# A change to a kernel

A Trainium2 kernel in raw Bass. Each change is traced through the code before it is run; then its result is given, and at the end why.

## The inputs

From the reference program:

~~~python
D_MODEL = 1024
BATCH = 1
SEQ = 256
DEPTH = 2
N_EVEN = (DEPTH + 1) // 2
N_ODD = DEPTH // 2
D_FF = 2816
NORM_EPS = 1e-6
BLOCK = 128
A_HEADS = 8
A_HEAD_DIM = 64
A_BRANCHES = ((128, 1), (512, 4), (2048, 16))
B_HEADS = 8
B_NOPE_DIM = 64
B_ROPE_DIM = 32
B_V_DIM = 64
B_Q_RANK = 256
B_KV_RANK = 128
ROPE_THETA = 10000.0
A_QKV = 3 * A_HEADS * A_HEAD_DIM
AB_IN = A_QKV + B_Q_RANK + B_KV_RANK + B_ROPE_DIM
AB_OUT = A_HEADS * A_HEAD_DIM + B_HEADS * B_V_DIM
C_HEADS = 16
C_HEAD_DIM = 64
C_IN = 3 * C_HEADS * C_HEAD_DIM
C_OUT = C_HEADS * C_HEAD_DIM
kernel_name = 'hybrid_dilated_mla_stickbreak_macaron'
_drawn_inputs = setup_inputs
def setup_inputs(seed: int = 0) -> dict:
    key = jax.random.key(seed)
    ks = jax.random.split(key, 16)
    f32 = jnp.float32
    def nrm(k, shape, fan_in):
        return jax.random.normal(k, shape, f32) * fan_in ** -0.5
    def gain(k, shape):
        return 1.0 + 0.02 * jax.random.normal(k, shape, f32)
    return {
        'x': jax.random.normal(ks[0], (BATCH, SEQ, D_MODEL), f32),
        'ffn_norm_g': gain(ks[1], (DEPTH, 2, D_MODEL)),
        'mix_norm_g': gain(ks[2], (DEPTH, D_MODEL)),
        'ffn_w_gate': nrm(ks[3], (DEPTH, 2, D_MODEL, D_FF), D_MODEL),
        'ffn_w_up': nrm(ks[4], (DEPTH, 2, D_MODEL, D_FF), D_MODEL),
        'ffn_w_down': nrm(ks[5], (DEPTH, 2, D_FF, D_MODEL), D_FF),
        'ab_w_in': nrm(ks[6], (N_EVEN, D_MODEL, AB_IN), D_MODEL),
        'mla_q_norm_g': gain(ks[7], (N_EVEN, B_Q_RANK)),
        'mla_w_uq': nrm(ks[8], (N_EVEN, B_Q_RANK, B_HEADS * (B_NOPE_DIM + B_ROPE_DIM)), B_Q_RANK),
        'mla_kv_norm_g': gain(ks[9], (N_EVEN, B_KV_RANK)),
        'mla_w_ukv': nrm(ks[10], (N_EVEN, B_KV_RANK, B_HEADS * (B_NOPE_DIM + B_V_DIM)), B_KV_RANK),
        'ab_w_out': nrm(ks[11], (N_EVEN, AB_OUT, D_MODEL), AB_OUT),
        'sb_w_in': nrm(ks[12], (N_ODD, D_MODEL, C_IN), D_MODEL),
        'sb_w_out': nrm(ks[13], (N_ODD, C_OUT, D_MODEL), C_OUT),
        'final_norm_g': gain(ks[14], (D_MODEL,)),
    }
def setup_inputs(seed=0):
    import zlib
    import numpy as np
    out = dict(_drawn_inputs(seed))
    spreads = {}
    factors = {'ffn_norm_g': 3.377,
     'mix_norm_g': 3.655,
     'mla_q_norm_g': 8.0,
     'mla_kv_norm_g': 8.0,
     'final_norm_g': 2.884}
    for name, (base, spread) in spreads.items():
        noise = np.random.default_rng([zlib.crc32(name.encode()), seed]).standard_normal(out[name].shape)
        drawn = base * np.exp(spread * noise) if base else spread * noise
        out[name] = __import__('jax').numpy.asarray(drawn.astype(out[name].dtype))
    for name, factor in factors.items():
        out[name] = (out[name] * factor).astype(out[name].dtype)
    return out
~~~

## The kernel

This version passes the check below. Parts that the changes do not touch are left out, as marked.

~~~python
import concourse.bass as bass
from concourse import mybir
from contextlib import ExitStack
P = 128
NEG = -1e30
def layout(D, F, SEQ):
    f, b, at_f, at_b = {}, {}, 0, 0
    for name, n in (("ident", P), ("neg_tri", P), ("neg_one", P), ("count", 3 * P),
                    ("cos", 2 * 9 * 16), ("sin", 2 * 9 * 16)):
        f[name] = (at_f, at_f + n)
        at_f += n
    for name, n in (("identb", P), ("slopes", 8 * P), ("dist", 3 * P), ("causal", 3 * P), ("strict", 3 * P)):
# ... lines 13 to 15 left out
def trunk_kernel(nc, x, ffn_norm_g, mix_norm_g, w_gate, w_up, w_down, ab_w_in, q_norm_g, w_uq, kv_norm_g,
# ... lines 17 to 19 left out
    _, SEQ, D = x.shape
    F = w_gate.shape[-1]
    EPS = 1e-6
    NT = SEQ // P
    KT = D // P
    HALF = D // 2
# ... lines 26 to 28 left out
    KS = ((0, 3), (3, 6), (6, 8))
    DH = 64
    H_A, H_B, H_C = 8, 8, 16
    QD, ROPE = 96, 32
    RQ, RKV = q_norm_g.shape[-1], kv_norm_g.shape[-1]
    LAT = RQ + RKV + ROPE
    A_QKV = 3 * H_A * DH
    PAIRS_A, PAIRS_C = H_A // 2, H_C // 2
    G_Q = 6 * KT
# ... lines 38 to 40 left out
    with ctx:
# ... lines 42 to 49 left out
        rows = sb("rows", [P, NT, D])
# ... lines 51 to 97 left out
        bank = [ctx.enter_context(nc.psum_tensor(f"bank{i}", [P, 512], fp32)) for i in range(8)]
# ... lines 99 to 113 left out
        s_used = [sem(f"weights_used{s}") for s in range(3)]
# ... lines 115 to 117 left out
        s_acc = sem("sublayer_summed")
# ... lines 119 to 121 left out
        s_rs = sem("rstd_ready")
# ... lines 123 to 128 left out
        s_gu = sem("gate_up_summed")
# ... lines 130 to 170 left out
        s_at = sem("weights_ready")
        s_oc = sem("stick_summed")
        s_oe = sem("stick_copied")
# ... lines 174 to 178 left out
        R_NORM = [(0, 0, 0)]
        for rounds in (FFN_ROUNDS, A_ROUNDS, FFN_ROUNDS, FFN_ROUNDS, C_ROUNDS, FFN_ROUNDS):
            R_NORM.append(tuple(a + b for a, b in zip(R_NORM[-1], rounds)))
        NORM_FFN, NORM_AB, NORM_C, NORM_END = [0, 2, 3, 5], 1, 4, 6
        R_FFN, R_AB, R_C = [R_NORM[n] for n in NORM_FFN], R_NORM[NORM_AB], R_NORM[NORM_C]
# ... lines 184 to 186 left out
        T_FFN, T_AB, T_AB_O, T_C, T_C_O = [0, 3, 4, 7], 1, 2, 5, 6
        WARM_UP = 4
        UP_BANKS = lambda c: (6, 7) if isinstance(c, int) and c == 0 else (0, 1)
        T_NORM = [0, 1, 3, 4, 5, 7]
# ... lines 191 to 196 left out
        def _(sp_):
            def load(slot, r, parts):
                if not (isinstance(r, int) and r == 0):
                    sp_.wait_ge(s_lo[slot], r)
                for dst, src in parts:
                    sp_.dma_start(dst, src).then_inc(s_raw[slot], 16)
            def load_up(f, c, slot):
                kt = slice(4 * slot, 4 * slot + 4)
                dst = raw[slot][:, :].rearrange("p (k b n) -> p k b n", k=4, b=2)
# ... lines 206 to 221 left out
            def load_block(w, R, r, col, n):
                src = w.rearrange("(k p) n -> p k n", p=P)
                for s, (a, b) in enumerate(KS):
                    dst = raw[s][:, 0:(b - a) * n].rearrange("p (k n) -> p k n", k=b - a)
                    load(s, R[s] + r, [(dst[:, 0:1, :], src[:, a:a + 1, bass.ds(col, n)]),
                                (dst[:, 1:, :], src[:, a + 1:b, bass.ds(col, n)])])
            def load_qk(w, R, r, j, width):
                src = w.rearrange("(k p) n -> p k n", p=P)
                for s, (a, b) in enumerate(KS):
                    dst = raw[s][:, 0:(b - a) * 2 * P].rearrange("p (k b n) -> p k b n", k=b - a, b=2)
# ... lines 232 to 263 left out
            for t in range(NT):
                sp_.wait_ge(s_y, t + 1)
                sp_.dma_start(out[0, t * P:(t + 1) * P, :], rows[:, t, :]).then_inc(s_out, 16)
            sp_.wait_ge(s_out, 16 * NT)
        @block.gpsimd
        def _(pool):
# ... lines 270 to 273 left out
            def root(n):
                pool.wait_ge(s_ms, n + 1)
                nc.gpsimd.tensor_tensor(rstd[:, :], ms[:, :], half_neg[:, 0:NT], ALU.pow).then_inc(s_rs, 1)
# ... lines 277 to 288 left out
            with pool.Fori(0, PAIRS_A - 1) as j:
                counted(j)
                pool.wait_ge(s_tq, j + 1)
                at = bass.ds(j * (2 * QD) + 2 * QD, 2 * QD)
# ... lines 293 to 299 stand in the diff
            A = nc.scalar.activation
            def split_hi(slot, r, n):
                act.wait_ge(s_raw[slot], r * 32 + 32)
                if not (isinstance(r, int) and r == 0):
                    act.wait_ge(s_used[slot], r)
                A(w_hi[slot][:, 0:n], raw[slot][:, 0:n], ACT.Copy).then_inc(s_hi[slot], 1)
            def squares(n):
                for t in range(NT):
# ... lines 308 to 315 left out
                    A(junk[:, :], xres[:, t, :], ACT.Square, accum_out=ss[:, t:t + 1]).then_inc(s_ss, 1)
            def transposed_hi(k, g0, tiles=range(KT)):
                for i in tiles:
                    if i % 2 == 0:
                        act.wait_ge(s_xt, 4 * k + i // 2 + 1)
                    if k + i == 0:
                        act.wait_ge(s_gc, 1)
                    src = bank[T_BANKS[k][i // 2]][:, (i % 2) * SEQ:(i % 2 + 1) * SEQ]
                    scale = 1.0 if g0 is None else g_col[:, g0 + i:g0 + i + 1]
                    A(t_hi[:, T_ORDER[k][i], :], src, ACT.Copy, scale=scale).then_inc(s_th, 1)
            def rstd_rows(n):
                act.wait_ge(s_rr, n)
                A(r_row[:, 0:SEQ], bank[7][:, 0:SEQ], ACT.Copy, scale=DH ** -0.5).then_inc(s_rc, 1)
# ... lines 329 to 345 stand in the diff
                        else:
                            act.wait_ge(s_used[1], c + (r0[1] + 1))
                        A(gate[:, t, :], bank[UP_BANKS(c)[t]][:, 0:CH], ACT.Silu, scale=rstd[:, t:t + 1]).then_inc(s_sg, 1)
                def hidden_hi(c, dst):
                    act.wait_ge(s_ht, c + (b + 1))
                    A(dst[:, 0:FT, :].rearrange("p k n -> p (k n)"), bank[2][:, :], ACT.Copy).then_inc(s_hh, 1)
                def body(c):
                    split_hi(0, c + r0[0], 2048)
# ... lines 354 to 358 left out
                with act.Fori(2, NCH) as c:
                    body(c)
                if n0:
                    split_hi(0, R_NORM[NORM_FFN[f] + 1][0], n0)
                silu(NCH - 1)
                split_hi(1, r0[1] + NCH, 2048)
                hidden_hi(NCH - 1, lt_hi)
            for a, src in ((0, ffn_norm_g.rearrange("l s (k p) -> (l s k) p", p=P)),
                           (4 * KT, mix_norm_g.rearrange("l (k p) -> (l k) p", p=P)),
# ... lines 368 to 381 stand in the diff
                for i, (a, n) in enumerate(((0, RQ), (RQ, RKV))):
                    act.wait_ge(s_ss, 2 * NT) if t + i == 0 else act.wait_ge(s_lss, 2 * t + i)
                    A(junk[:, 0:n], bank[t][:, a:a + n], ACT.Square, scale=rstd[:, t:t + 1],
                      accum_out=lat_ss[:, t, i:i + 1]).then_inc(s_lss, 1)
            for t in range(NT):
                A(q_b[:, t, 8 * QD + DH:9 * QD], bank[t][:, RQ + RKV:LAT], ACT.Copy, scale=rstd[:, t:t + 1]).then_inc(s_qb, 1)
            for s, (a, b) in enumerate(KS):
                split_hi(s, r[s] + 2, (b - a) * 2 * P)
            rstd_rows(1)
            act.wait_ge(s_lt, 1)
            for i in range(3):
                A(lt_hi[:, i, :], bank[2 + i // 2][:, (i % 2) * SEQ:(i % 2 + 1) * SEQ], ACT.Copy,
                  scale=g_col[:, G_Q + i:G_Q + i + 1]).then_inc(s_lth, 1)
            act.wait_ge(s_used[2], r[2] + 2)
            act.wait_ge(s_half, 3)
            for t in range(NT):
                A(v_a[:, t, :].rearrange("p (h d) -> p h d", d=DH + 1)[:, :, 0:DH],
                  bank[4 + t][:, :].rearrange("p (h d) -> p h d", d=DH), ACT.Copy, scale=rstd[:, t:t + 1]).then_inc(s_vc, 1)
# ... lines 400 to 402 left out
            act.wait_ge(s_used[2], r[2] + 4)
            for t in range(NT):
                for i in range(2):
                    A(v_b[:, t, i * 4 * (DH + 1):(i + 1) * 4 * (DH + 1)].rearrange("p (h d) -> p h d", d=DH + 1)[:, :, 0:DH],
                      bank[2 * t + i][:, :].rearrange("p (h d) -> p h d", d=2 * DH)[:, :, DH:2 * DH],
                      ACT.Copy).then_inc(s_vb, 1)
            split_hi(0, r[0] + 4, 3 * 2 * P)
            act.wait_ge(s_used[1], r[1] + 4)
            for t in range(NT):
                for i in range(2):
                    A(q_b[:, t, i * 4 * QD:(i + 1) * 4 * QD], bank[4 + 2 * t + i][:, 0:4 * QD], ACT.Copy,
                      scale=float(QD) ** -0.5).then_inc(s_qb, 1)
            def exps(n, e):
                act.wait_ge(s_mx, 2 * n + (e + 1))
                A(pr[e][:, 0:P], bank[e][:, 0:P], ACT.Exp, bias=nmax[:, e, 0:1])
                A(pr[e][:, P:], bank[e][:, P:3 * P], ACT.Exp, bias=nmax[:, e, 1:2]).then_inc(s_ex, 1)
            def mla_copied(j):
                act.wait_ge(s_tq, 1 + j)
                A(qk_b[0][0:QD, :], bank[5][0:QD, :], ACT.Copy).then_inc(s_qbt[0], 1)
            def probs_copied(n):
# ... lines 423 to 425 left out
                A(pt[0][:, :], bank[2][:, 0:3 * P], ACT.Copy).then_inc(s_pe[0], 1)
            def ab_pair(j, n0):
# ... lines 428 to 432 left out
                A(pt[0][:, :], bank[2][:, 0:3 * P], ACT.Copy).then_inc(s_pe[0], 1)
# ... lines 434 to 439 left out
            A(q_st[:, :, :], q_b[:, :, 0:2 * QD], ACT.Copy).then_inc(s_st, 1)
# ... lines 441 to 448 left out
            transposed_hi(T_AB_O, None, range(0, 2))
# ... lines 450 to 452 left out
            transposed_hi(T_AB_O, None, range(2, 4))
            split_out(0, 1)
            probs_copied(2 * j + 1)
            transposed_hi(T_AB_O, None, range(4, 6))
            split_out(1, 0)
# ... lines 458 to 469 stand in the diff
                split_hi(s, r[s] + 1, (b - a) * HALF)
            def v_half(n):
                act.wait_ge(s_used[2], r[2] + n + 1)
                for t in range(NT):
                    A(v_c[:, t, n * HALF:(n + 1) * HALF], bank[2 * n + t][:, :], ACT.Copy, scale=rstd[:, t:t + 1]).then_inc(s_vc, 1)
            act.wait_ge(s_rs, NORM_C + 1)
            v_half(0)
            split_hi(0, r[0] + 2, 3 * 2 * P)
# ... lines 478 to 482 left out
            def stick_logs(j, u):
                for e in range(2):
                    act.wait_ge(s_z, 2 * j + (e + 1))
                    A(sp_abs[e][:, :], bank[Z_BANKS[u][e]][:, 0:3 * P], ACT.Abs).then_inc(s_za, 1)
                for e in range(2):
                    act.wait_ge(s_za, 2 * j + (e + 1))
                    A(sp_exp[e][:, :], sp_abs[e][:, :], ACT.Exp, scale=-1.0).then_inc(s_ze, 1)
                for e in range(2):
                    act.wait_ge(s_ze, 2 * j + (e + 1))
                    A(sp_log[e][:, :], sp_exp[e][:, :], ACT.Ln, bias=1.0).then_inc(s_zl, 1)
            def stick_hi(j):
                for e in range(2):
                    act.wait_ge(s_sp, 2 * j + (e + 1))
                    A(sp_hi[e][:, :], sp[e][:, :], ACT.Copy).then_inc(s_sh, 1)
            def stick_exp(j, u):
                for e in range(2):
                    act.wait_ge(s_cs, 2 * j + (e + 1))
# ... lines 500 to 506 stand in the diff
            stick_logs(0, 0)
            stick_hi(0)
            with act.Fori(0, PAIRS_C // 2 - 1) as i:
                for u in range(2):
                    j = i * 2 + u
                    for s, (a, b) in enumerate(KS):
# ... lines 513 to 519 stand in the diff
                split_hi(s, r[s] + (2 + PAIRS_C), (b - a) * HALF)
# ... lines 521 to 534 stand in the diff
        @block.vector
        def _(dve):
            V = nc.vector
            def split_lo(slot, r, n):
                dve.wait_ge(s_hi[slot], r + 1)
                V.tensor_tensor(w_lo[slot][:, 0:n], raw[slot][:, 0:n], w_hi[slot][:, 0:n].bitcast(fp32),
                                ALU.subtract).then_inc(s_lo[slot], 1)
            def residual(n, scale, parts):
                for p in parts:
                    h, t = divmod(p, NT)
                    if n - 1 in NORM_FFN:
                        dve.wait_ge(s_acc, ACC_NORM[n - 1] + p + 1) if p < 3 else dve.wait_ge(s_used[1], R_NORM[n][1])
                    elif t == 0:
                        dve.wait_ge(s_acc, ACC_NORM[n - 1] + h + 1)
                    else:
                        dve.wait_ge(s_used[2], R_NORM[n][2] - 1 + h)
                    xs = xres[:, t, h * HALF:(h + 1) * HALF]
                    V.scalar_tensor_tensor(out=xs, in0=acc[t][h][:, :], scalar=scale, in1=xs,
                                           op0=ALU.mult, op1=ALU.add).then_inc(s_x, 1)
            def means(n):
                dve.wait_ge(s_ss, NT * n + NT)
                V.tensor_scalar(ms[:, :], ss[:, :], 1.0 / D, EPS, op0=ALU.mult, op1=ALU.add).then_inc(s_ms, 1)
            def rstd_columns(n):
                dve.wait_ge(s_rs, n + 1)
                V.tensor_copy(r_sq[:, :, :], rstd[:, :].unsqueeze(2).to_broadcast([P, NT, P])).then_inc(s_rb, 1)
            def qk_scaled(b, r, k, n):
                dve.wait_ge(s_used[2], r)
                if isinstance(n, int) and n == 0:
                    dve.wait_ge(s_rc, 2 * k)
                V.tensor_tensor(qk_t[:, :], bank[b][:, :], r_row[:, :], ALU.mult).then_inc(s_qkc, 1)
            def transposed_lo(k, g0, tiles=range(KT)):
                for i in tiles:
                    if i % 2 == 0:
                        dve.wait_ge(s_th, KT * k + i + 2)
                    src = bank[T_BANKS[k][i // 2]][:, (i % 2) * SEQ:(i % 2 + 1) * SEQ]
                    hi = t_hi[:, T_ORDER[k][i], :].bitcast(fp32)
                    if g0 is None:
                        V.tensor_tensor(t_lo[:, T_ORDER[k][i], :], src, hi, ALU.subtract).then_inc(s_tl, 1)
# ... lines 573 to 597 stand in the diff
                                               scalar=rstd[:, t:t + 1], in1=gate[:, t, :],
                                               op0=ALU.mult, op1=ALU.mult).then_inc(s_h, 1)
                def hidden_lo(c, hi, lo):
                    dve.wait_ge(s_hh, c + (b + 1))
                    hi, lo = (x[:, 0:FT, :].rearrange("p k n -> p (k n)") for x in (hi, lo))
                    V.tensor_tensor(lo, bank[2][:, :], hi.bitcast(fp32), ALU.subtract).then_inc(s_hl, 1)
                def body(c):
                    split_lo(0, c + r0[0], 2048)
                    hidden(c - 1)
                    split_lo(1, c + r0[1], 2048)
                    hidden_lo(c - 1, h_hi, h_lo)
                    split_lo(2, c + (r0[2] - 1), 2048)
# ... lines 610 to 629 stand in the diff
                V.tensor_scalar(lat_ms[:, :, i:i + 1], lat_ss[:, :, i:i + 1], 1.0 / n, EPS, op0=ALU.mult, op1=ALU.add).then_inc(s_lms, 1)
            dve.wait_ge(s_lrs, 1)
            dve.wait_ge(s_qb, 2)
            for t in range(NT):
                for i, (a, n) in enumerate(((0, RQ), (RQ, RKV))):
                    V.tensor_scalar(lat[:, t, a:a + n], bank[t][:, a:a + n], rstd[:, t:t + 1], lat_rstd[:, t, i:i + 1],
                                    op0=ALU.mult, op1=ALU.mult).then_inc(s_ln, 1)
            for s, (a, b) in enumerate(KS):
# ... lines 638 to 647 left out
            dve.wait_ge(s_used[2], r[2] + 4)
            for t in range(NT):
                for i in range(2):
                    dve.wait_ge(s_vb, 2 * t + i + 1)
                    V.tensor_copy(k_b[:, t, i * 4 * QD:(i + 1) * 4 * QD].rearrange("p (h d) -> p h d", d=QD)[:, :, 0:DH],
                                  bank[2 * t + i][:, :].rearrange("p (h d) -> p h d", d=2 * DH)[:, :, 0:DH]).then_inc(s_kb, 1)
# ... lines 654 to 659 left out
            for i, (u, w) in enumerate(((x1, cos), (x2, sin), (x1, sin), (x2, cos))):
                V.tensor_tensor(rot[i][:, :, :, :], u, w, ALU.mult).then_inc(s_rt, 1)
            dve.wait_ge(s_rt, 4)
            V.tensor_tensor(x1, rot[0][:, :, :, :], rot[1][:, :, :, :], ALU.subtract).then_inc(s_ro, 1)
            V.tensor_tensor(x2, rot[2][:, :, :, :], rot[3][:, :, :, :], ALU.add).then_inc(s_ro, 1)
            dve.wait_ge(s_ro, 2)
            kr = q9[:, :, 8:9, DH:QD].to_broadcast([P, NT, H_B, ROPE])
            V.tensor_copy(k_b[:, :, :].rearrange("p t (h d) -> p t h d", d=QD)[:, :, :, DH:QD], kr).then_inc(s_kr, 1)
            dve.wait_ge(s_kr, 1)
            V.tensor_copy(k_st[:, :, :], k_b[:, :, 0:2 * QD]).then_inc(s_st, 1)
            def maxima(n, e):
                dve.wait_ge(s_sc, 2 * n + (e + 1))
                V.tensor_reduce(nmax[:, e, 0:1], bank[e][:, 0:P], AX.X, ALU.max, negate=True)
                V.tensor_reduce(nmax[:, e, 1:2], bank[e][:, P:3 * P], AX.X, ALU.max, negate=True).then_inc(s_mx, 1)
            def outputs(n, col):
                dve.wait_ge(s_pv, n + 1)
                o = bank[7][:, 0:4 * (DH + 1)].rearrange("p (t h d) -> p t h d", t=NT, h=2)
                V.reciprocal(rden[:, :, :, :], o[:, :, :, DH:DH + 1]).then_inc(s_rd, 1)
                dve.wait_ge(s_rd, n + 1)
                V.tensor_tensor(rows[:, :, bass.ds(col, P)].rearrange("p t (h d) -> p t h d", h=2), o[:, :, :, 0:DH],
                                rden[:, :, :, :].to_broadcast([P, NT, 2, DH]), ALU.mult).then_inc(s_on, 1)
            def mla_copied(j):
                dve.wait_ge(s_tq, 1 + j)
                V.tensor_copy(qk_b[1][0:QD, :], bank[6][0:QD, :]).then_inc(s_qbt[1], 1)
            def probs_copied(n):
                dve.wait_ge(s_pt, 2 * n + 2)
                V.tensor_copy(pt[1][:, :], bank[3][:, 0:3 * P]).then_inc(s_pe[1], 1)
# ... lines 687 to 714 left out
            transposed_lo(T_AB_O, None, range(2, 4))
            split_out(0, 1)
            outputs(2 * j, j * P)
            probs_copied(2 * j + 1)
            transposed_lo(T_AB_O, None, range(4, 6))
            outputs(2 * j + 1, j * P + HALF)
            split_out(1, 0)
# ... lines 722 to 734 stand in the diff
                split_lo(s, r[s] + 1, (b - a) * HALF)
            rstd_columns(NORM_C)
            for s, (a, b) in enumerate(KS):
                split_lo(s, r[s] + 2, (b - a) * 2 * P)
            for name, dst in (("neg_tri", tri_r), ("neg_one", one_r)):
                V.tensor_copy(dst[:, :], tf(name)).then_inc(s_tri, 1)
            qk_scaled(4, r[2] + 3, 2, 0)
            def stick_softplus(j, u):
                for e in range(2):
                    dve.wait_ge(s_zl, 2 * j + (e + 1))
                    V.scalar_tensor_tensor(out=sp[e][:, :], in0=bank[Z_BANKS[u][e]][:, 0:3 * P], scalar=0.0, in1=sp_log[e][:, :],
                                           op0=ALU.max, op1=ALU.add).then_inc(s_sp, 1)
            def stick_lo(j):
                for e in range(2):
                    dve.wait_ge(s_sh, 2 * j + (e + 1))
                    V.tensor_tensor(sp_lo[e][:, :], sp[e][:, :], sp_hi[e][:, :].bitcast(fp32), ALU.subtract).then_inc(s_sl, 1)
            for s, (a, b) in enumerate(KS):
# ... lines 752 to 779 stand in the diff
            dve.wait_ge(s_gf, 16)
            dve.wait_ge(s_rs, NORM_END + 1)
            for t in range(NT):
                V.scalar_tensor_tensor(out=rows[:, t, :], in0=xres[:, t, :], scalar=rstd[:, t:t + 1], in1=g_fin[:, :],
                                       op0=ALU.mult, op1=ALU.mult).then_inc(s_y, 1)
        @block.tensor
        def _(pe):
            MM = nc.tensor.matmul
            pe.sem_inc(s_on, 1)
            pe.sem_inc(s_oe, 1)
            def mm3(dst, a_hi, a_lo, b_hi, b_lo, start, stop):
                MM(dst, a_hi, b_hi, start=start, stop=False)
                MM(dst, a_hi, b_lo, start=False, stop=False)
                return MM(dst, a_lo, b_hi, start=False, stop=stop)
            def transpose_bank(k, src, t, b):
                for i in (0, 1):
                    at, c = i * SEQ + t * P, T_ORDER[k][2 * b + i] * P
# ... lines 797 to 805 stand in the diff
            def rstd_transposed(k):
                pe.wait_ge(s_rb, k)
                for t in range(NT):
                    end = MM(bank[7][:, t * P:(t + 1) * P], r_sq[:, t, :], ident, start=t == 0, stop=t == 1,
# ... lines 810 to 816 stand in the diff
                    for i, k in enumerate(tiles):
                        if t == 0 and T_k is not None:
                            pe.wait_ge(s_tl, KT * T_k + T_ORDER[T_k].index(k) + 1)
                        hi, lo = (x[:, k, t * P:(t + 1) * P] for x in lhs)
                        for m, o in enumerate(outs):
                            c = (i * len(outs) + m) * n
                            end = mm3(o, hi, lo, w_hi[slot][:, c:c + n], w_lo[slot][:, c:c + n],
# ... lines 824 to 837 stand in the diff
                for k in range(a, b):
                    for i in range(2):
                        c = ((k - a) * 2 + i) * P
                        dst = bk[:, i * SEQ:(i + 1) * SEQ]
                        hi, lo = w_hi[slot][:, c:c + P], w_lo[slot][:, c:c + P]
                        MM(dst, hi, t_hi[:, k, :], start=k == 0 and i == 0, stop=False, skip_group_check=True)
                        MM(dst, hi, t_lo[:, k, :], start=False, stop=False, skip_group_check=True)
                        end = MM(dst, lo, t_hi[:, k, :], start=False, stop=k == KT - 1 and i == 1, skip_group_check=True)
                end.then_inc(s_used[slot], 1)
# ... lines 847 to 855 stand in the diff
                        for k in range(FT):
                            end = nc.tensor.transpose(bank[2][:, k * SEQ + t * P:k * SEQ + (t + 1) * P],
                                                      hid[:, t, k * P:(k + 1) * P], ident)
                    end.then_inc(s_ht, 1)
                def down_part(hidden, slot, t, h, first, last):
                    for k in range(FT):
                        hi, lo = (x[:, k, t * P:(t + 1) * P] for x in hidden)
                        at = slice((k * 2 + h) * HALF, (k * 2 + h + 1) * HALF)
# ... lines 864 to 866 left out
                def down(c, first, turn_next=False):
                    pe.wait_ge(s_hl, c + (b + 1))
                    pe.wait_ge(s_lo[2], c + (r0[2] + 1))
# ... lines 870 to 874 left out
                    end.then_inc(s_used[2], 1)
                def last_down(c):
                    pe.wait_ge(s_hl, c + (b + 1))
                    pe.wait_ge(s_lo[1], r0[1] + NCH + 1)
                    for p in range(4):
                        h, t = divmod(p, NT)
# ... lines 881 to 888 stand in the diff
                up(1, 1)
                down(0, True)
                with pe.Fori(2, NCH - 1) as c:
                    turn(c - 1)
                    up(c, 0)
                    up(c, 1)
# ... lines 895 to 901 left out
            for i in range(WARM_UP):
                MM(bank[6][:, :], v_a[:, 0, 0:P], v_a[:, 0, 0:HALF], start=True, stop=True)
            pe.wait_ge(s_id, 16)
            pe.wait_ge(s_gr, 4 * 16)
            nc.tensor.transpose(bank[7][:, 0:N_G], g_rows[0:N_G, :], ident[0:N_G, 0:N_G]).then_inc(s_gt, 1)
            for t in range(NT):
                pe.wait_ge(s_in[t], 16)
                for b in range(KT // 2):
# ... lines 910 to 916 stand in the diff
            for t in range(NT):
                for i in range(3):
                    end = nc.tensor.transpose(bank[2 + i // 2][:, (i % 2) * SEQ + t * P:(i % 2) * SEQ + (t + 1) * P],
                                              lat[:, t, i * P:(i + 1) * P], ident)
# ... lines 921 to 934 left out
            def scores_a(j):
                pe.wait_ge(s_qkc, j + 1)
                for e in range(2):
# ... lines 938 to 940 left out
                    MM(bank[e][:, P:3 * P], q[:, P:SEQ], k, start=False, stop=True, skip_group_check=True).then_inc(s_sc, 1)
            def scores_b(j):
                for e in range(2):
# ... lines 944 to 947 left out
                    MM(bank[e][:, P:3 * P], q[:, P:SEQ], k, start=False, stop=True, skip_group_check=True).then_inc(s_sc, 1)
# ... lines 949 to 952 left out
            def weigh(n, v, col):
# ... lines 954 to 956 left out
                for t in range(NT):
                    for e in range(2):
                        w = DH + 1
                        dst = bank[7][:, (2 * t + e) * w:(2 * t + e + 1) * w]
# ... lines 961 to 980 left out
            def ab_pair(j):
# ... lines 982 to 987 left out
                weigh(2 * j, v_a, j * (2 * (DH + 1)))
                turn_mla_probs(j)
                project_qk(2, j + (r[2] + 4), bank[4])
                weigh(2 * j + 1, v_b, j * (2 * (DH + 1)))
            pe.wait_ge(s_qb, 2 + 1)
            with pe.Fori(0, PAIRS_A - 1) as j:
                ab_pair(j)
            def turn_outputs(b):
# ... lines 996 to 1002 stand in the diff
            turn_outputs(0)
            turn_counted(j)
            scores_b(j)
            turn_outputs(1)
            weigh(2 * j, v_a, j * (2 * (DH + 1)))
            pe.wait_ge(s_tl, KT * T_AB_O + 3)
            part(0, 0)
# ... lines 1010 to 1012 left out
            def part_of_slot_1(tiles, there):
                pe.wait_ge(s_tl, KT * T_AB_O + there)
                for t in range(NT):
                    for k in tiles:
                        hi, lo = (x[:, k, t * P:(t + 1) * P] for x in T)
                        at = slice((k - KS[1][0]) * HALF, (k - KS[1][0] + 1) * HALF)
                        end = mm3(acc[t][0][:, :], hi, lo, w_hi[1][:, at], w_lo[1][:, at], False, False)
                return end
            pe.wait_ge(s_lo[1], r[1] + (4 + PAIRS_A))
# ... lines 1022 to 1038 stand in the diff
                    rstd_transposed(2)
            for s in range(3):
                project_qk(s, r[s] + 2, bank[4])
            pe.wait_ge(s_vc, 3 * NT)
            pe.wait_ge(s_tri, 2)
            def stick_z(j, u):
                pe.wait_ge(s_qkc, j + (PAIRS_A + 1))
# ... lines 1046 to 1062 left out
            def stick_weigh(j):
                pe.wait_ge(s_oe, j + 1)
                for e in range(2):
                    pe.wait_ge(s_at, 2 * j + (e + 1))
                    for t in range(NT):
                        dst = bank[5][:, (2 * t + e) * DH:(2 * t + e + 1) * DH]
                        for i in range(t + 1):
                            c = (t + i) * P
                            end = MM(dst, pr[e][:, c:c + P], v_c[:, i, bass.ds(j * P + e * DH, DH)],
                                     start=t == 0 and e == 0, stop=e == 1 and t == 1 and i == 1, skip_group_check=True)
                end.then_inc(s_oc, 1)
            stick_z(0, 0)
            for s in range(3):
                project_qk(s, r[s] + 3, bank[4])
            with pe.Fori(0, PAIRS_C // 2 - 1) as i:
                for u in range(2):
# ... lines 1079 to 1087 stand in the diff
                    for t in range(NT):
                        transpose_bank(T_C_O, rows, t, b)
            j = PAIRS_C - 2
# ... lines 1091 to 1110 stand in the diff
def tables(np):
    f, nf, b, nb = layout(1024, 2816, 256)
    tf, tb = np.zeros((P, nf), np.float32), np.zeros((P, nb), np.float32)
    row, col = np.arange(P)[:, None], np.arange(P)[None, :]
# ... lines 1115 to 1131 left out
        put(tf, f, name, np.repeat(fn(ang).reshape(2, P, 1, 16).transpose(1, 0, 2, 3), 9, axis=2))
# ... lines 1133 to 1149 left out
~~~

## The check

Each version is built for the chip and then run in the instruction-level simulator with its race detector on. The run must end, and the outputs must be finite and agree with the reference within bounds. A version can fail by a data race, a semaphore race, a deadlock, NaN or inf, wrong values, a read of memory that it has not written, or a refusal by the build. The simulator fills memory that was never written with NaN and refuses most reads of bytes that still belong to an earlier tile. The race detector takes semaphore waits and drains, with what follows from them, as order. Queue order serves between TensorE's matmuls and transposes, except in the row-tile case below; on another engine it does not order a compute instruction's write after an earlier compute instruction's read, whatever the distance. It also counts as data races, when nothing orders them, two engines on one PSUM bank and 32-partition quadrant, reads included; two matmuls from different row tiles of one tiling mode into one bank and quadrant; and two Pool instructions in which different Q7 cores both read or both write the same 16 partitions, the cores being counted from each operand's start partition. A wait on an engine's compute instruction covers its earlier compute instructions. Most reads of SBUF or PSUM bytes last written under another tensor's name are refused, padding included.

## Change 1, to the kernel above

~~~diff
--- before.py
+++ after.py
@@ -293,7 +293,7 @@
                 nc.gpsimd.tensor_copy(q_st[:, :, :], q_b[:, :, at]).then_inc(s_st, 1)
                 nc.gpsimd.tensor_copy(k_st[:, :, :], k_b[:, :, at]).then_inc(s_st, 1)
             counted(PAIRS_A - 1)
-            for n in (2, 3, 4, 5, 6):
+            for n in range(2, NORM_END + 1):
                 root(n)
         @block.scalar
         def _(act):
@@ -329,17 +329,17 @@
                 A(r_row[:, SEQ:], bank[7][:, 0:SEQ], ACT.Copy).then_inc(s_rc, 1)
             def ffn(f, n0):
                 r0, b = R_FFN[f], f * NCH
-                if f != 2:
-                    act.preload_act_table(ACT.Silu)
+                if f == 0:
                     split_hi(0, r0[0], 2048)
-                if f == 0:
                     act.wait_ge(s_gt, 1)
                     A(g_col[:, 0:N_G], bank[7][:, 0:N_G], ACT.Copy).then_inc(s_gc, 1)
-                transposed_hi(T_FFN[f], f * KT)
+                transposed_hi(T_FFN[f], f * KT, range(0, 4))
                 split_hi(1, r0[1], 2048)
+                transposed_hi(T_FFN[f], f * KT, range(4, 8))
                 squares(NORM_FFN[f])
-                act.wait_ge(s_rs, NORM_FFN[f] + 1)
                 def silu(c):
+                    if isinstance(c, int) and c == 0:
+                        act.wait_ge(s_rs, NORM_FFN[f] + 1)
                     for t in range(NT):
                         if t == 0:
                             act.wait_ge(s_gu, c + (b + 1))
@@ -368,14 +368,17 @@
                            (G_Q, q_norm_g.rearrange("l (k p) -> (l k) p", p=P)),
                            (G_KV, kv_norm_g.rearrange("l (k p) -> (l k) p", p=P))):
                 act.dma_start(g_rows[a:a + src.shape[0], :], src).then_inc(s_gr, 16)
+            act.preload_act_table(ACT.Silu)
             ffn(0, 3 * LAT)
             r = R_AB
-            transposed_hi(T_AB, 4 * KT)
+            transposed_hi(T_AB, 4 * KT, range(0, 4))
             split_hi(1, r[1], 3 * LAT)
+            transposed_hi(T_AB, 4 * KT, range(4, 8))
             split_hi(2, r[2], 2 * LAT)
+            split_hi(0, r[0] + 1, 3 * H_A * DH)
             squares(NORM_AB)
-            for s, (a, b) in enumerate(KS):
-                split_hi(s, r[s] + 1, (b - a) * H_A * DH)
+            split_hi(1, r[1] + 1, 3 * H_A * DH)
+            split_hi(2, r[2] + 1, 2 * H_A * DH)
             act.wait_ge(s_rs, NORM_AB + 1)
             act.wait_ge(s_used[2], r[2] + 1)
             for t in range(NT):
@@ -458,12 +461,15 @@
             split_out(0, 2)
             transposed_hi(T_AB_O, None, range(6, 8))
             split_out(1, 1)
+            act.preload_act_table(ACT.Silu)
+            split_hi(0, R_FFN[1][0], 2048)
             split_out(1, 2)
             ffn(1, 2048)
             ffn(2, 3 * HALF)
             r = R_C
-            transposed_hi(T_C, 5 * KT)
+            transposed_hi(T_C, 5 * KT, range(0, 4))
             split_hi(1, r[1], 3 * HALF)
+            transposed_hi(T_C, 5 * KT, range(4, 8))
             split_hi(2, r[2], 2 * HALF)
             squares(NORM_C)
             for s, (a, b) in enumerate(KS):
@@ -500,7 +506,7 @@
                     A(pr[e][:, :], bank[Z_BANKS[u][e]][:, 0:3 * P], ACT.Exp).then_inc(s_at, 1)
             def stick_copy(j):
                 act.wait_ge(s_oc, j + 1)
-                A(rows[:, :, bass.ds(j * P, P)], bank[5][:, 0:SEQ].rearrange("p (t n) -> p t n", t=NT),
+                A(rows[:, :, j * P:(j + 1) * P], bank[5][:, 0:SEQ].rearrange("p (t n) -> p t n", t=NT),
                   ACT.Copy).then_inc(s_oe, 1)
             for s, (a, b) in enumerate(KS):
                 split_hi(s, r[s] + 3, (b - a) * 2 * P)
@@ -513,7 +519,6 @@
                         split_hi(s, j + (r[s] + 4), (b - a) * 2 * P)
                     stick_exp(j, u)
                     stick_logs(j + 1, 1 - u)
-                    stick_copy(j)
                     stick_hi(j + 1)
             j = PAIRS_C - 2
             for s, (a, b) in enumerate(KS):
@@ -521,14 +526,17 @@
             stick_exp(j, 0)
             transposed_hi(T_C_O, None, range(0, 2))
             stick_logs(j + 1, 1)
+            transposed_hi(T_C_O, None, range(2, 4))
+            stick_hi(j + 1)
+            transposed_hi(T_C_O, None, range(4, 6))
             stick_copy(j)
-            stick_hi(j + 1)
-            transposed_hi(T_C_O, None, range(2, 6))
             stick_exp(j + 1, 1)
             split_hi(0, r[0] + (3 + PAIRS_C), 3 * HALF)
             stick_copy(j + 1)
             split_hi(1, r[1] + (3 + PAIRS_C), 3 * HALF)
             transposed_hi(T_C_O, None, range(6, 8))
+            act.preload_act_table(ACT.Silu)
+            split_hi(0, R_FFN[3][0], 2048)
             split_hi(2, r[2] + (3 + PAIRS_C), 2 * HALF)
             ffn(3, 0)
             squares(NORM_END)
@@ -573,25 +581,26 @@
                     else:
                         V.scalar_tensor_tensor(out=t_lo[:, i, :], in0=src, scalar=g_col[:, g0 + i:g0 + i + 1], in1=hi,
                                                op0=ALU.mult, op1=ALU.subtract).then_inc(s_tl, 1)
-            def normed(n, scale, g0):
-                residual(n, scale, (2,))
+            def normed(n, scale, g0, n1):
+                if n:
+                    residual(n, scale, (2,))
                 transposed_lo(T_NORM[n], g0, range(0, 2))
-                residual(n, scale, (3,))
-                transposed_lo(T_NORM[n], g0, range(2, 8))
+                if n:
+                    residual(n, scale, (3,))
+                transposed_lo(T_NORM[n], g0, range(2, 4))
+                split_lo(1, R_NORM[n][1], n1)
+                transposed_lo(T_NORM[n], g0, range(4, 8))
             def ffn(f, scale, n0):
                 r0, b, n = R_FFN[f], f * NCH, NORM_FFN[f]
-                if f:
+                if f == 0:
+                    split_lo(0, r0[0], 2048)
+                elif n - 1 in NORM_FFN:
                     residual(n, scale, (0, 1))
-                if f != 2:
-                    split_lo(0, r0[0], 2048)
-                if f:
-                    normed(n, scale, f * KT)
-                else:
-                    transposed_lo(T_FFN[f], f * KT)
-                split_lo(1, r0[1], 2048)
+                normed(n, scale, f * KT, 2048)
                 means(NORM_FFN[f])
-                dve.wait_ge(s_rs, NORM_FFN[f] + 1)
                 def hidden(c):
+                    if isinstance(c, int) and c == 0:
+                        dve.wait_ge(s_rs, NORM_FFN[f] + 1)
                     for t in range(NT):
                         dve.wait_ge(s_sg, (c + b) * NT + (t + 1))
                         V.scalar_tensor_tensor(out=hid[:, t, :], in0=bank[UP_BANKS(c)[t]][:, CH:2 * CH],
@@ -610,20 +619,20 @@
                 body(1)
                 with dve.Fori(2, NCH) as c:
                     body(c)
-                if n0:
-                    split_lo(0, R_NORM[n + 1][0], n0)
                 hidden(NCH - 1)
                 split_lo(1, r0[1] + NCH, 2048)
                 hidden_lo(NCH - 1, lt_hi, lt_lo)
+                if n0:
+                    split_lo(0, R_NORM[n + 1][0], n0)
             ffn(0, None, 3 * LAT)
             r = R_AB
             residual(NORM_AB, 0.5, (0, 1))
-            normed(NORM_AB, 0.5, 4 * KT)
-            split_lo(1, r[1], 3 * LAT)
+            normed(NORM_AB, 0.5, 4 * KT, 3 * LAT)
             split_lo(2, r[2], 2 * LAT)
+            split_lo(0, r[0] + 1, 3 * H_A * DH)
             means(NORM_AB)
-            for s, (a, b) in enumerate(KS):
-                split_lo(s, r[s] + 1, (b - a) * H_A * DH)
+            split_lo(1, r[1] + 1, 3 * H_A * DH)
+            split_lo(2, r[2] + 1, 2 * H_A * DH)
             rstd_columns(NORM_AB)
             dve.wait_ge(s_lss, 4)
             for i, n in enumerate((RQ, RKV)):
@@ -722,13 +731,14 @@
             split_out(0, 2)
             transposed_lo(T_AB_O, None, range(6, 8))
             split_out(1, 1)
+            residual(NORM_FFN[1], 1.0, (0, 1))
             split_out(1, 2)
+            split_lo(0, R_FFN[1][0], 2048)
             ffn(1, 1.0, 2048)
             ffn(2, 0.5, 3 * HALF)
             r = R_C
             residual(NORM_C, 0.5, (0, 1))
-            normed(NORM_C, 0.5, 5 * KT)
-            split_lo(1, r[1], 3 * HALF)
+            normed(NORM_C, 0.5, 5 * KT, 3 * HALF)
             split_lo(2, r[2], 2 * HALF)
             means(NORM_C)
             for s, (a, b) in enumerate(KS):
@@ -752,28 +762,33 @@
                 split_lo(s, r[s] + 3, (b - a) * 2 * P)
             stick_softplus(0, 0)
             stick_lo(0)
+            qk_scaled(4, r[2] + 4, 2, 1)
             with dve.Fori(0, PAIRS_C // 2 - 1) as i:
                 for u in range(2):
                     j = i * 2 + u
-                    split_lo(0, j + (r[0] + 4), 3 * 2 * P)
-                    split_lo(1, j + (r[1] + 4), 3 * 2 * P)
-                    qk_scaled(4, j + (r[2] + 4), 2, j + 1)
-                    split_lo(2, j + (r[2] + 4), 2 * 2 * P)
+                    for s, (a, b) in enumerate(KS):
+                        split_lo(s, j + (r[s] + 4), (b - a) * 2 * P)
                     stick_softplus(j + 1, 1 - u)
                     stick_lo(j + 1)
+                    qk_scaled(4, j + (r[2] + 5), 2, j + 2)
+                    dve.wait_ge(s_oc, j + 1)
+                    V.tensor_copy(rows[:, :, bass.ds(j * P, P)],
+                                  bank[5][:, 0:SEQ].rearrange("p (t n) -> p t n", t=NT)).then_inc(s_oe, 1)
             j = PAIRS_C - 2
             split_lo(0, r[0] + (2 + PAIRS_C), 3 * HALF)
             split_lo(1, r[1] + (2 + PAIRS_C), 3 * HALF)
-            qk_scaled(4, r[2] + (2 + PAIRS_C), 2, j + 1)
             split_lo(2, r[2] + (2 + PAIRS_C), 2 * HALF)
             transposed_lo(T_C_O, None, range(0, 2))
             stick_softplus(j + 1, 1)
+            transposed_lo(T_C_O, None, range(2, 4))
             stick_lo(j + 1)
-            transposed_lo(T_C_O, None, range(2, 6))
+            transposed_lo(T_C_O, None, range(4, 6))
             split_lo(0, r[0] + (3 + PAIRS_C), 3 * HALF)
             split_lo(1, r[1] + (3 + PAIRS_C), 3 * HALF)
             transposed_lo(T_C_O, None, range(6, 8))
+            residual(NORM_FFN[3], 1.0, (0, 1))
             split_lo(2, r[2] + (3 + PAIRS_C), 2 * HALF)
+            split_lo(0, R_FFN[3][0], 2048)
             ffn(3, 1.0, 0)
             residual(NORM_END, 0.5, range(4))
             means(NORM_END)
@@ -797,9 +812,9 @@
                     end = nc.tensor.transpose(bank[T_BANKS[k][b]][:, at:at + P], src[:, t, c:c + P], ident)
                 if t == NT - 1:
                     end.then_inc(s_xt, 1)
-            def turn_residual(n, h):
-                if n < NORM_END:
-                    for t in range(NT):
+            def turn_residual(n, h, tiles=range(NT)):
+                if 0 < n < NORM_END:
+                    for t in tiles:
                         pe.wait_ge(s_x, 4 * (n - 1) + 2 * h + t + 1)
                         for b in (2 * h, 2 * h + 1):
                             transpose_bank(T_NORM[n], xres, t, b)
@@ -810,7 +825,7 @@
                              skip_group_check=True)
                 end.then_inc(s_rr, 1)
             T = (t_hi, t_lo)
-            def by_slot(slot, r, tiles, lhs, n, dst, first, last, tile_done=None, T_k=None):
+            def by_slot(slot, r, tiles, lhs, n, dst, first, last, tile_done=None, T_k=None, between=None):
                 pe.wait_ge(s_lo[slot], r + 1)
                 for t in range(NT):
                     outs = dst(t)
@@ -824,14 +839,16 @@
                                       first and i == 0, last and i == len(tiles) - 1)
                     if t == 0 and tile_done is not None:
                         end.then_inc(tile_done, 1)
+                    if t == 0 and between is not None:
+                        between()
                 end.then_inc(s_used[slot], 1)
-            def block_round(R, r, n, dst, k=None):
+            def block_round(R, r, n, dst, k=None, between=None):
                 for s, (a, b) in enumerate(KS):
-                    by_slot(s, R[s] + r, range(a, b), T, n, dst, s == 0, s == 2, T_k=k)
-            def project_part(R, r, k, h, slot):
+                    by_slot(s, R[s] + r, range(a, b), T, n, dst, s == 0, s == 2, T_k=k, between=between if s == 0 else None)
+            def project_part(R, r, k, h, slot, between=None):
                 a, b = KS[slot]
                 by_slot(slot, R[slot] + r + h, range(a, b), T, HALF, lambda t: [acc[t][h][:, :]], slot == 0, slot == 2,
-                        s_acc if slot == 2 else None, T_k=k)
+                        s_acc if slot == 2 else None, T_k=k, between=between)
             def project_qk(slot, r, bk):
                 a, b = KS[slot]
                 pe.wait_ge(s_lo[slot], r + 1)
@@ -847,9 +864,9 @@
             def ffn(f):
                 r0, b = R_FFN[f], f * NCH
                 n = NORM_FFN[f]
-                def up(c, slot, k=None):
+                def up(c, slot, k=None, between=None):
                     by_slot(slot, c + r0[slot], range(4 * slot, 4 * slot + 4), T, 2 * CH, lambda t: [bank[UP_BANKS(c)[t]][:, :]],
-                            slot == 0, slot == 1, s_gu if slot == 1 else None, T_k=k)
+                            slot == 0, slot == 1, s_gu if slot == 1 else None, T_k=k, between=between)
                 def turn(c):
                     for t in range(NT):
                         pe.wait_ge(s_h, (c + b) * NT + (t + 1))
@@ -881,8 +898,8 @@
                         if p == 3:
                             turn_residual(n + 1, 0)
                         down_part((lt_hi, lt_lo), 1, t, h, False, True).then_inc(s_acc if p < 3 else s_used[1], 1)
-                    turn_residual(n + 1, 1)
-                up(0, 0, T_FFN[f])
+                    turn_residual(n + 1, 1, (0,))
+                up(0, 0, T_FFN[f], lambda: turn_residual(n, 1, (1,)))
                 up(0, 1, T_FFN[f])
                 up(1, 0)
                 turn(0)
@@ -910,7 +927,7 @@
                     transpose_bank(T_FFN[0], xres, t, b)
             ffn(0)
             r = R_AB
-            block_round(r, 0, LAT, lambda t: [bank[t][:, 0:LAT]], k=T_AB)
+            block_round(r, 0, LAT, lambda t: [bank[t][:, 0:LAT]], T_AB, lambda: turn_residual(NORM_AB, 1, (1,)))
             block_round(r, 1, H_A * DH, lambda t: [bank[4 + t][:, :]])
             rstd_transposed(1)
             pe.wait_ge(s_ln, 4)
@@ -996,7 +1013,7 @@
                 for t in range(NT):
                     transpose_bank(T_AB_O, rows, t, b)
             j = PAIRS_A - 1
-            part = lambda h, s: project_part(R_AB, 3 + PAIRS_A, T_AB_O, h, s)
+            part = lambda h, s, between=None: project_part(R_AB, 3 + PAIRS_A, T_AB_O, h, s, between)
             scores_a(j)
             turn_mla(j)
             pe.wait_ge(s_on, 1 + 2 * j)
@@ -1022,17 +1039,16 @@
             part_of_slot_1((4, 5), KT - 2)
             pe.wait_ge(s_on, 1 + 2 * PAIRS_A)
             turn_outputs(3)
-            part(1, 0)
-            part_of_slot_1((3,), KT - 1).then_inc(s_used[1], 1)
+            part(1, 0, lambda: part_of_slot_1((3,), KT - 1).then_inc(s_used[1], 1))
             part(0, 2)
             part(1, 1)
             turn_residual(NORM_AB + 1, 0)
             part(1, 2)
-            turn_residual(NORM_AB + 1, 1)
+            turn_residual(NORM_AB + 1, 1, (0,))
             ffn(1)
             ffn(2)
             r = R_C
-            block_round(r, 0, HALF, lambda t: [bank[t][:, :]], k=T_C)
+            block_round(r, 0, HALF, lambda t: [bank[t][:, :]], T_C, lambda: turn_residual(NORM_C, 1, (1,)))
             for s, (a, b) in enumerate(KS):
                 by_slot(s, r[s] + 1, range(a, b), T, HALF, lambda t: [bank[2 + t][:, :]], s == 0, s == 2)
                 if s == 0:
@@ -1079,9 +1095,9 @@
                     j = i * 2 + u
                     stick_sums(j, u)
                     stick_z(j + 1, 1 - u)
-                    stick_weigh(j)
                     for s in range(3):
                         project_qk(s, j + (r[s] + 4), bank[4])
+                    stick_weigh(j)
             def outputs_turned(bs, pairs):
                 pe.wait_ge(s_oe, 1 + pairs)
                 for b in bs:
@@ -1091,20 +1107,20 @@
             stick_sums(j, 0)
             outputs_turned((0,), 2)
             stick_z(j + 1, 1)
+            pe.wait_ge(s_at, 2 * j + 2)
+            outputs_turned((1, 2), 6)
             stick_weigh(j)
-            outputs_turned((1, 2), 6)
-            part = lambda h, s: project_part(R_C, 2 + PAIRS_C, T_C_O, h, s)
+            part = lambda h, s, between=None: project_part(R_C, 2 + PAIRS_C, T_C_O, h, s, between)
             part(0, 0)
             stick_sums(j + 1, 1)
-            part(0, 1)
-            stick_weigh(j + 1)
+            part(0, 1, lambda: stick_weigh(j + 1))
             outputs_turned((3,), 8)
             part(1, 0)
             part(0, 2)
             part(1, 1)
             turn_residual(NORM_C + 1, 0)
             part(1, 2)
-            turn_residual(NORM_C + 1, 1)
+            turn_residual(NORM_C + 1, 1, (0,))
             ffn(3)
 _INS = ["x", "ffn_norm_g", "mix_norm_g", "ffn_w_gate", "ffn_w_up", "ffn_w_down", "ab_w_in", "mla_q_norm_g",
         "mla_w_uq", "mla_kv_norm_g", "mla_w_ukv", "ab_w_out", "sb_w_in", "sb_w_out", "final_norm_g"]
~~~

### Trace

1. Diff, in order.
 - Pool: `range(2, NORM_END + 1)` gives the same 2..6.
 - ACT `ffn`: transposed tiles 0-3, slot 1 split, tiles 4-7; the `s_rs` wait moves into `silu(0)`; table preloads move.
 - ACT AB: slot 0 round 1 split before `squares`. AB and C tails: early split of slot 0 for FFN 1 and 3. ACT C: `stick_copy` leaves the loop and the tail is reordered.
 - DVE: `normed` gains `n1` and the slot 1 split; `residual(.., (0, 1))` moves into the AB and C tails; `qk_scaled` runs one pair ahead; DVE copies bank 5 into `rows` and increments `s_oe`.
 - PE: `turn_residual` gains `tiles`, `by_slot` gains `between`; `stick_weigh` comes after the projections; the AB and C tails are reordered.

2. Signatures. `block_round(r, 0, LAT, dst, T_AB, lambda)` matches `(R, r, n, dst, k, between)`. `part(1, 0, lambda)` reaches `project_part(..., h, s, between)`, and `up(0, 0, T_FFN[f], lambda)` matches. In `by_slot`, t=1 reassigns `end` after `between()`, so `s_used` still lands on the last matmul.

3. Does the halved turn deadlock? `up(0, 0)` at t=0 waits `s_tl` for tiles 0..3. Turns with h=0 follow xres columns 0:512, which are tiles 0..3, so banks 0,1 of the turn hold exactly these. They need two `s_xt` increments, both given by `turn_residual(n, 0)`. ACT `range(0, 4)` waits 4k+1 and 4k+2, then splits slot 1, then waits 4k+3, which comes from `turn_residual(n, 1, (1,))` between the tiles. DVE does `residual (2)`, lo 0-1, `residual (3)`, lo 2-3, slot 1 split, lo 4-7. `residual (3)` needs only `last_down`'s end on `s_used[1]`. `up(0, 0)` also needs `s_lo[0]`: f=0 splits first, f=2 gets it from the end of `ffn(1)`, f=1 and f=3 from the tails. No cycle. For n=0, `0 < n` and `if n:` skip both halves.

4. Does the early write of `up(0, 0)` at t=0 hit an unread accumulator? It targets `UP_BANKS(0)[0]` = bank 6, now after `s_x` for p=2 but before p=3. The `acc` definition is left out. What the printed lines imply: in C, `part(0, 0)` writes `acc[t][0]` while bank 5 still holds pair 6 sums, so neither is 5. In AB, `part(0, 0)` precedes `probs_copied(2j+1)` through banks 2,3 and outputs in bank 7; FFN up after round 0 and turn use 0,1,2. That leaves 4 and 6 for `acc[t][0]`, so p=3 is not in bank 6. Bank 7 is written at t=1 only, after the lambda's wait on p=3. The placement is consistent. For AB and C, `block_round` writes bank 0 at t=0, last used by FFN up and read before `turn`.

5. Are split transposes harmful? Both halves of a turn go to one bank, t=0 earlier and t=1 later, with `s_xt` only at t=1. Nothing between writes that bank: bank 6 or bank 0 alone is targeted, and the turned banks must be distinct from the up destination, as tiles 4-7 may still be unread when `up(0, 0)` finishes in either version. The exact `T_BANKS` values are left out.

6. `qk_scaled` counts. Pair 0 waits `r+3`, pair 1 (before the loop) `r+4`, in loop pair j+2 waits `j+r+5`. j=0: round 4 done; j=3: `r+8`, pair 5; j=5: `r+10`, pair 7. Projections in the loop are rounds 4..9, so `s_used[2]` reaches r+10 exactly. `stick_z(j+1)` needs `s_qkc` = j+6: pair 1 gives 6 for j=0. Bank 4 overwrite: `project_qk` round j+4 follows `stick_z(j+1)`, which waited for the read of pair j+1. `qk_t` overwrite: pair j+2 waits for a projection issued after `stick_z(j+1)` on PE. Both orders hold; the removed tail call is pair 7, already produced.

7. Loop liveness, j=0. PE: sums 0, z 1, project 4, weigh 0. ACT: split round 4 (needs `s_used` r+4, done before), exp 0, logs 1, hi 1. DVE: lo round 4, softplus 1, lo 1, qk 2, then `wait_ge(s_oc, 1)`. Weigh 0 needs `s_oe` 1 (PE's own increment) and `s_at` 2. Nothing PE needs before weigh sits after DVE's wait. j=5: weigh waits `s_oe` 6, from DVE's copy of pair 4. Good.

8. WAR in the loop. `pr[e]` is rewritten by exp(j+1) after `s_cs` of sums(j+1), which PE issues after weigh(j). `stick_z(j+1)` overwrites the bank that exp(j-1) read: weigh(j-1) waited `s_at` 2j before it. `sp` is rewritten by softplus(j+1) after z(j+1), itself after sums(j), which consumed stick_lo(j); this covers the same-engine read on DVE too.

9. `s_oe` now has PE, DVE and ACT increments: could a wait be met by the wrong one? DVE brings it to 7. ACT's copy of pair 6 waits `s_oc` 7, which follows `stick_weigh(6)`, whose wait is `s_oe` 7. So ACT's 8 and 9 come after all DVE ones. `outputs_turned((0,), 2)` waits 3, met by DVE's second copy. Ordered.
 `rows` writes by DVE wait for `s_oc` on PE, later than PE's reads of the AB rows. DVE reading PSUM bank 5 and writing fp32 SBUF is legal, and weigh(j+1) waits for that read.

10. C tail. `pe.wait_ge(s_at, 14)` plus `s_oe` 7 in `outputs_turned((1, 2), 6)` equal what weigh 6 used to supply. ACT: exp 6, hi 0-1, logs 7, hi 2-3, stick_hi 7, hi 4-5, copy 6. DVE: lo 0-1, softplus 7, lo 2-3, stick_lo 7, lo 4-5. Turned banks need only exp 6 and pair 5's copy, so no cycle. Weigh 7 inside `part(0, 1)` needs `s_oe` 8 (copy 6, after weigh 6) and `s_at` 16 (exp 7, after sums 7, already issued). It writes bank 5; `part(1, 0)` follows the `s_oe` 9 wait.

11. Tails' splits. ACT `split_hi(0, R_FFN[3][0])` needs `part(1, 0)` done, and it sits before the last slot 2 split. `part(1, 0)` and `part(0, 2)` need only earlier splits. DVE's `residual(.., (0, 1))` waits for `part(0, 2)`, which does not need the slot 2 split of h=1. The SP load order is left out, but a slot 2 load waits only on `s_lo[2]` of the earlier round. AB is the same shape, with `part_of_slot_1((3,))` inside `part(1, 0)` after `turn_outputs(3)`, and its `s_used[1]` increment precedes `part(1, 1)`.

12. AB front. ACT split of slot 0 round 1 waits for `block_round` slot 0, including the lambda, which needs `s_x` of p=3 from DVE's `normed`; DVE reaches it before its own wait. Widths 3, 3, 2 times 512 match `KS`. `squares` follows on ACT and `means` on DVE.

13. Moved `s_rs` waits. `hidden(0)` and `silu(0)` are the first readers of rstd in FFN, and their argument is a Python 0, since `UP_BANKS` rests on the same test. `ms` is rewritten only after `hidden(0)` has waited for Pool's read.

14. Forecast: no fault found. The riskiest new access is the bank 6 write before p=3 is read, closed by `acc` placement as inferred in step 4 and by the lambda ahead of t=1. Next is DVE's `rows` copy, closed by `dve.wait_ge(s_oc, j + 1)`. The remaining doubt is in the unseen bank tables.

Verdict before the run: it passes the check (chance of passing: 82 in 100).

### Result

The version passed the check.

## Why change 1 passed

A near version was refused by the build:

~~~text
ValueError: I-618 (InstTensorCopy): ins[0], tensor 'bank5', is in PSUM, which the Pool engine (nc.gpsimd) cannot read or write, and the compiler refuses it. Issue this instruction on nc.vector or nc.scalar, or give it a tensor in SBUF
  line 1161, in kernel: trunk_kernel(nc, *args, out)
  line 268, in trunk_kernel: @block.gpsimd
  line 300, in _: nc.gpsimd.tensor_copy(rows[:, :, bass.ds(j * P, P)],
~~~

From that version to this one:

~~~diff
--- before.py
+++ after.py
@@ -294,11 +294,5 @@
                 nc.gpsimd.tensor_copy(k_st[:, :, :], k_b[:, :, at]).then_inc(s_st, 1)
             counted(PAIRS_A - 1)
-            for n in range(2, NORM_C + 1):
-                root(n)
-            with pool.Fori(0, PAIRS_C) as j:
-                pool.wait_ge(s_oc, j + 1)
-                nc.gpsimd.tensor_copy(rows[:, :, bass.ds(j * P, P)],
-                                      bank[5][:, 0:SEQ].rearrange("p (t n) -> p t n", t=NT)).then_inc(s_oe, 1)
-            for n in range(NORM_C + 1, NORM_END + 1):
+            for n in range(2, NORM_END + 1):
                 root(n)
         @block.scalar
@@ -511,4 +505,8 @@
                     act.wait_ge(s_cs, 2 * j + (e + 1))
                     A(pr[e][:, :], bank[Z_BANKS[u][e]][:, 0:3 * P], ACT.Exp).then_inc(s_at, 1)
+            def stick_copy(j):
+                act.wait_ge(s_oc, j + 1)
+                A(rows[:, :, j * P:(j + 1) * P], bank[5][:, 0:SEQ].rearrange("p (t n) -> p t n", t=NT),
+                  ACT.Copy).then_inc(s_oe, 1)
             for s, (a, b) in enumerate(KS):
                 split_hi(s, r[s] + 3, (b - a) * 2 * P)
@@ -532,6 +530,8 @@
             stick_hi(j + 1)
             transposed_hi(T_C_O, None, range(4, 6))
+            stick_copy(j)
             stick_exp(j + 1, 1)
             split_hi(0, r[0] + (3 + PAIRS_C), 3 * HALF)
+            stick_copy(j + 1)
             split_hi(1, r[1] + (3 + PAIRS_C), 3 * HALF)
             transposed_hi(T_C_O, None, range(6, 8))
@@ -763,16 +763,18 @@
             stick_softplus(0, 0)
             stick_lo(0)
+            qk_scaled(4, r[2] + 4, 2, 1)
             with dve.Fori(0, PAIRS_C // 2 - 1) as i:
                 for u in range(2):
                     j = i * 2 + u
-                    split_lo(0, j + (r[0] + 4), 3 * 2 * P)
-                    split_lo(1, j + (r[1] + 4), 3 * 2 * P)
-                    qk_scaled(4, j + (r[2] + 4), 2, j + 1)
-                    split_lo(2, j + (r[2] + 4), 2 * 2 * P)
+                    for s, (a, b) in enumerate(KS):
+                        split_lo(s, j + (r[s] + 4), (b - a) * 2 * P)
                     stick_softplus(j + 1, 1 - u)
                     stick_lo(j + 1)
+                    qk_scaled(4, j + (r[2] + 5), 2, j + 2)
+                    dve.wait_ge(s_oc, j + 1)
+                    V.tensor_copy(rows[:, :, bass.ds(j * P, P)],
+                                  bank[5][:, 0:SEQ].rearrange("p (t n) -> p t n", t=NT)).then_inc(s_oe, 1)
             j = PAIRS_C - 2
             split_lo(0, r[0] + (2 + PAIRS_C), 3 * HALF)
-            qk_scaled(4, r[2] + (2 + PAIRS_C), 2, j + 1)
             split_lo(1, r[1] + (2 + PAIRS_C), 3 * HALF)
             split_lo(2, r[2] + (2 + PAIRS_C), 2 * HALF)
~~~

The change takes the pair copies out of ScalarE's loop. The copy reads `bank[5]`, which is PSUM, so its engine must be one that can reach PSUM. Here VectorE's `V.tensor_copy(rows[:, :, bass.ds(j * P, P)], ...)` serves pairs 0 to 5, and ScalarE's `stick_copy` serves pairs 6 and 7.

The near version gave all eight to `nc.gpsimd.tensor_copy`. The message names I-618, `ins[0]`, tensor `bank5`, and the build refused it. The PSUM page states the same rule: GpSimd cannot touch PSUM.

Order was the other risk. `dve.wait_ge(s_oc, j + 1)` puts each copy after its sums. The increment of `s_oe` feeds `pe.wait_ge(s_oe, j + 1)` in `stick_weigh`, so bank 5 is not rewritten early. PE gives 1 and VectorE brings it to 7. ScalarE's copy of pair 6 waits for `s_oc` 7, which follows the weigh that waited for `s_oe` 7, so the increments of the two engines are ordered.

The wait sits last in VectorE's trip, after `qk_scaled(4, j + (r[2] + 5), 2, j + 2)`, and PE projects before `stick_weigh(j)`, so neither engine blocks the other.

On a chip. No chip run of this version is shown, and a pass in the simulator leaves that open.

The trace in hindsight. The forecast was right. Steps 7 and 9 decided it: the loop's liveness, the `s_oe` counts 1, 7, 8 and 9, and VectorE's legal read of bank 5, the very point on which the near version was refused. Step 3 is too broad in one sentence: `residual (3)` needs `last_down`'s end on `s_used[1]` only after an FFN. For `ffn(1)` and `ffn(3)` the preceding norm is not in `NORM_FFN`, so it waits on `s_used[2]` for the end of `part(1, 2)`. PE issues that before the half turn, so the conclusion stands. Step 4 inferred where `acc` lies from left-out lines, step 5 lacked `T_BANKS`, step 3 took `T_ORDER` to keep tiles 0 to 3 in the first half, and step 11 lacked the SP load order. The pass settles for the checker that none of these conflicts or deadlocks; it does not show the tables themselves.

To carry over. When a copy out of a PSUM bank moves to another engine, check first that the engine can reach PSUM, then recount the semaphore that frees the bank, including which engine makes each increment and what orders them.
